# A change to a kernel

A Trainium2 kernel in Tile. Each change is traced through the code before it is run; then its result is given, and at the end why.

## The inputs

From the reference program:

~~~python
D_MODEL = 1024
BATCH = 1
SEQ = 256
DEPTH = 2
GRID_W = 64
N_META = 16
HEAD_DIM = 64
ATTN_HEADS = 8
ATTN_KV_HEADS = 2
ATTN_GROUP = ATTN_HEADS // ATTN_KV_HEADS
ATTN_WIDTH = ATTN_HEADS * HEAD_DIM
ATTN_KV_WIDTH = ATTN_KV_HEADS * HEAD_DIM
NA_HEADS = 8
NA_WIDTH = NA_HEADS * HEAD_DIM
NA_KH_MAX = 8
NA_KW = 16
Q_BLOCK = 128
ROPE_THETA = 10000.0
EPS = 1e-6
IN_SPLITS = (ATTN_WIDTH, ATTN_KV_WIDTH, ATTN_KV_WIDTH, ATTN_WIDTH,
             NA_WIDTH, NA_WIDTH, NA_WIDTH, NA_WIDTH, D_MODEL, D_MODEL)
IN_COLS = ATTN_WIDTH * 2 + ATTN_KV_WIDTH * 2 + NA_WIDTH * 4 + D_MODEL * 2
DEPTH_2 = 1
PLE_DIM = 256
D_FF = 2816
GLA_HEADS = 4
GLA_DK = 128
GLA_DV = 256
GLA_LOWRANK = 16
GLA_TAU = 16.0
GLA_CHUNK = 64
DSA_HEADS = 8
DSA_LATENT = 128
IDX_HEADS = 8
IDX_DIM = 64
TOPK_MAX = 256
REL_BUCKETS = 32
REL_MAX_DIST = 128
D_IN = sum(IN_SIZES)
_drawn_inputs = setup_inputs
def setup_inputs(seed=0):
    out = dict(first_inputs(seed))
    for name, value in second_inputs(seed + 1).items():
        if name != "x":
            out[name + "_2"] = value
    return out
def setup_inputs(seed=0):
    import zlib
    import numpy as np
    out = dict(_drawn_inputs(seed))
    spreads = {}
    factors = {'norm_g': 3.783,
     'q_norm_g': 8.0,
     'k_norm_g': 8.0,
     'na_rpb': 4.697,
     'gla_alpha_b_2': 4.781,
     'gla_out_norm_2': 3.929,
     'ckv_norm_2': 5.708,
     'ffn2_norm_2': 3.33,
     'ple_norm_2': 6.654}
    for name, (base, spread) in spreads.items():
        noise = np.random.default_rng([zlib.crc32(name.encode()), seed]).standard_normal(out[name].shape)
        drawn = base * np.exp(spread * noise) if base else spread * noise
        out[name] = __import__('jax').numpy.asarray(drawn.astype(out[name].dtype))
    for name, factor in factors.items():
        out[name] = (out[name] * factor).astype(out[name].dtype)
    return out
~~~

## The kernel

This version passes the check below. Parts that the changes do not touch are left out, as marked.

~~~python
from contextlib import ExitStack
from inspect import isgenerator
import numpy as np
import concourse.bass as bass
import concourse.tile as tile
from concourse import mybir
from concourse._compat import with_exitstack
F32 = mybir.dt.float32
F32R = mybir.dt.float32r
I32 = mybir.dt.int32
U8 = mybir.dt.uint8
AF = mybir.ActivationFunctionType
OP = mybir.AluOpType
# ... lines 14 to 16 left out
EPS = 1e-6
NEG = -1e30
TAKEN = -3e38
P = 128
NR = 256
NM = 16
NT = NR + NM
# ... lines 24 to 26 left out
AHEAD = 3
A_BUFS = 64
LEVELS = (64, 32, 16, 8, 4, 2, 1)
# ... lines 30 to 41 left out
def hybrid_kernel(ctx: ExitStack, tc: tile.TileContext, wst, xt, pt, gains, c0, c1, c2, lmaskc, alpha, relb, rpb, out):
    nc = tc.nc
    V, S, G, PE = nc.vector, nc.scalar, nc.gpsimd, nc.tensor
    sb = ctx.enter_context(tc.tile_pool(name="sb", bufs=1))
    ps = ctx.enter_context(tc.tile_pool(name="ps", bufs=1, space=PSUM))
# ... lines 47 to 52 left out
    def act(w=NT, dt=F32, p=P):
        assert w <= NT
        return sb.tile([P, NT], dt, tag="a", name=nm("a"), bufs=A_BUFS)[:p, :w]
    def til(shape, tag, bufs=1, dt=F32, pool=None):
        return (pool or sb).tile(shape, dt, tag=tag, name=nm(tag), bufs=bufs)
    def bank(tag):
        return ps.tile([P, 512], F32, tag=tag, name=nm(tag), bufs={"mm": 3, "at": 4, "st": 1}[tag])
    def view(ap, dims):
        return bass.AP(tensor=ap.tensor, offset=ap.offset, ap=[ap.ap[0]] + dims)
    def mm(o, l, r, start=True, stop=True):
        PE.matmul(o, l, r, start=start, stop=stop)
# ... lines 64 to 94 left out
    def flush():
        gs = []
        while pending and (pending[0][2] is None or pending[0][2]()):
            evac, b, _ = pending.pop(0)
# ... lines 99 to 120 left out
    def spawn(name, g):
        def run():
            yield from g
        s = (name, run())
        sides.append(s)
    def finish(*names):
        while any(n not in done for n in names) or pending:
            tick()
    def step(pe=None, p1=None, p2=None):
        for f in (pe, p1, p2):
            if f:
                f()
            yield
    def rest(n=1):
        for _ in range(3 * n):
# ... lines 136 to 154 left out
    def proj(acts, n, evac, need=None):
# ... lines 156 to 166 left out
    def split(x, scale, n=NT, pool=None):
# ... lines 168 to 173 left out
    def split_into(hl, x, scale):
        S.activation(hl[0], x, AF.Copy, scale=scale)
        V.scalar_tensor_tensor(hl[1], x, scale, hl[0].bitcast(F32), op0=OP.mult, op1=OP.subtract)
# ... lines 177 to 179 left out
        for _ in range(3):
# ... lines 181 to 192 left out
    class Norm:
# ... lines 194 to 196 left out
        def add(self, x):
            self.parts(x)
            self.squares(self.k - 1)
        def parts(self, x):
# ... lines 201 to 204 left out
        def squares(self, k):
            for i, g in enumerate((1.0,) if self.inner is None else (1.0, self.inner[:, k:k + 1])):
                sq = til([P, NT], "sq" if k else "sqacc", 2)[:, :self.n]
# ... lines 208 to 212 left out
        def ready(self):
            return self.rb is not None
        def stats(self, slack=1):
# ... lines 216 to 219 left out
            def pe():
                G.memset(v, 1.0)
                for j, acc in enumerate(self.accs):
                    for i in range(nt):
                        w = min(P, n - i * P)
                        mm(b[:w, 4 * j + i:4 * j + i + 1], acc[:, i * P:i * P + w], one_x)
# ... lines 226 to 242 left out
            def pe():
                bcast([self.rc[:, i:i + 1] for i in range(nt)], n, bb)
                if self.inner is not None:
                    bcast([self.outer[:, i:i + 1] for i in range(nt)], n, bb[:, 256:])
            def p1():
                rb = til([P, NT], "rb", 2)[:, :n]
# ... lines 249 to 256 left out
        V.tensor_tensor(z, b, rb, op=OP.mult)
        S.activation(t, z, AF.Tanh, scale=0.5)
        V.scalar_tensor_tensor(t, t, 1.0, z, op0=OP.add, op1=OP.mult)
        return t
    def gate(b, rb, n, t=None):
        t = act(n) if t is None else t
        V.tensor_tensor(t, b, rb, op=OP.mult)
        S.activation(t, t, AF.Tanh, scale=0.5)
        return t
# ... lines 266 to 272 left out
    q1 = b1.enter_context(tc.tile_pool(name="q1", bufs=1))
# ... lines 274 to 286 left out
    ptt = sb.tile([P, 2, NR], F32, tag="ptt", name="ptt")
    nc.sync.dma_start(ptt, pt)
    ident, avg = cns["ident"], cns["avg"]
    one_x, half_h, one_128, one_256, eps_x = avg[:, 0:1], avg[:, 1:3], avg[:, 3:4], avg[:, 4:5], avg[:, 5:6]
    norm = Norm(gn[:, G_NORM:], NT)
    for k, x in enumerate(xs):
        norm.parts(x)
        if k < 3:
            split_hi(0, *pieces[k])
            split_lo(0, *pieces[k])
# ... lines 297 to 306 stand in the diff
    for l in range(2):
        t = dr.tile([P, pitch], F32, name=f"rows{l}")
        rows.append(t)
    def rotations(l):
        r = []
        for j in range(2):
            cg, sg = til([P, NT], "rot", 4, pool=q1), til([P, NT], "rot", 4, pool=q1)
            c0 = G_QK + 4 * l + 2 * j
            G.tensor_scalar(cg, cns["cos"], gn[:, c0:c0 + 1], None, op0=OP.mult)
            G.tensor_scalar(sg, cns["sin"], gn[:, c0 + 1:c0 + 2], None, op0=OP.mult)
# ... lines 317 to 324 left out
    def load_bias(l, bl):
        for c in range(2):
            t = til([P, 8, 176], "bias", 2, pool=q1)
            bl.append(t)
            for kr in range(4):
                nc.sync.dma_start(t[:, :, 40 * kr:40 * kr + 40],
                                  bass.AP(tensor=rows[l].tensor, offset=rows[l].offset + kr * 79 + 39 - 8 * c,
                                          ap=[[pitch - 1, P], [316, 8], [1, 40]]))
                yield from step()
# ... lines 334 to 341 stand in the diff
        def p2():
# ... lines 343 to 356 stand in the diff
            S.activation(sq, b, AF.Square)
            V.tensor_tensor(r1, b, cg[:, :n], op=OP.mult)
            V.stream_shuffle(sh, b, mask=[(i + 16) % 32 for i in range(32)])
            V.tensor_tensor(sh, sh, sg[:, :n], op=OP.mult)
            V.tensor_tensor(r1, r1, sh, op=OP.add)
            return r1
        ksq = act()
        def ev_k(b):
            st8["kr"] = rope(b, NT, cgk, sgk, ksq)
        def ev_v(b):
            st8["vraw"] = act()
            S.activation(st8["vraw"], b, AF.Copy)
        proj(hl, NT, ev_k)
        proj(hl, NT, ev_v)
        qs, sqs = [], []
# ... lines 372 to 378 stand in the diff
            qs.append(rope(b, n, cgq, sgq, sq))
            sqs.append(sq)
            if meta_q:
                G.tensor_copy(qpack[:, t], qs[t][:, NR:NT])
                G.tensor_copy(spack[:, t], sq[:, NR:NT])
        for _ in range(4):
            proj(hl, n, ev_q)
        bias = []
        spawn(f"bias{l}", load_bias(l, bias))
        oa, ob, sza, szb = [], [], [], []
        def side_a():
            hm = til([P, 24], "hm", pool=q1)
            hs = til([P, 24], "hs", pool=q1)
            va = til([P, 3, P], "va", pool=q1)
            st = bank("st")
# ... lines 394 to 399 stand in the diff
                        mm(st[:, 10 * i + 2 + 2 * t:10 * i + 4 + 2 * t], sqs[t][:, i * P:(i + 1) * P], half_h)
                mm(st[:NM, 20:22], ksq[:, NR:NT], half_h)
                if meta_q:
                    for kv in range(2):
                        s = slice(64 * kv, 64 * kv + 64)
                        mm(st[s, 22:23], spack[s].rearrange("p t m -> p (t m)"), avg[s, 6:7], stop=False)
                        mm(st[s, 22:23], accm.rearrange("p t m -> p (t m)"), eps_x, start=False)
            def p1():
                V.scalar_tensor_tensor(hm[:, :20].rearrange("p (i h) -> p i h", i=2),
                                       view(v[:, 0:2], [[1, 2], [0, 10]]), EPS,
                                       st[:, :20].rearrange("p (i h) -> p i h", i=2), op0=OP.mult, op1=OP.add)
                V.scalar_tensor_tensor(hm[:NM, 20:22], v[:NM, 2:3].to_broadcast([NM, 2]), EPS, st[:NM, 20:22],
# ... lines 412 to 428 left out
            def p1():
                V.tensor_tensor(kT, st8["kr"], kb_[:, :NT], op=OP.mult)
                for i in range(3):
                    w = min(P, NT - i * P)
                    S.activation(va[:w, i], bv[:w, i * P:i * P + P], AF.Copy, scale=rc[:w, i:i + 1])
            yield from step(pe, p1)
            def soft(srcs, cols):
                mx = til([P, 4], "mx", 6)
                outs = [act() for _ in srcs]
                k = len(srcs)
                f1, p2 = softmax2(srcs, ([hs[:, c:c + 1] for c in cols], [mx[:, 2 + i:3 + i] for i in range(k)]), outs)
                def p1():
                    for i, (b, c) in enumerate(zip(srcs, cols)):
                        V.tensor_reduce(mx[:, i:i + 1], b, AX.X, OP.max, negate=True)
                        V.tensor_tensor(mx[:, 2 + i:3 + i], mx[:, i:i + 1], hs[:, c:c + 1], op=OP.mult)
                    f1()
# ... lines 445 to 448 left out
                def pe():
                    for kv in range(2):
                        s = slice(64 * kv, 64 * kv + 64)
                        mm(b[s, :NT], qpack[s].rearrange("p t m -> p (t m)"), kT[s])
# ... lines 453 to 457 left out
                def pe():
                    for i in range(3):
                        w = min(P, NT - i * P)
                        PE.transpose(b[:w, i * P:(i + 1) * P], prs["m"][0][:, i * P:i * P + w], ident)
                def p1():
                    V.tensor_copy(pt[:, :2].rearrange("p a b -> p (a b)"), b[:, :256])
                    V.tensor_copy(pt[:NM, 2], b[:NM, 256:384])
                return pe, p1
            def scores(g):
                t, kv = divmod(g, 2)
                s = slice(64 * kv, 64 * kv + 64)
                bs = [bank("at") for _ in range(2)]
                def pe():
                    for i in range(2):
                        mm(bs[i][:, :NT], qs[t][s, i * P:(i + 1) * P], kT[s])
                p1, p2, prs[g] = soft([b[:, :NT] for b in bs], [10 * i + 2 + 2 * t + kv for i in range(2)])
                return pe, p1, p2
            def turn(g):
                b, b3 = bank("at"), bank("at")
                pr = prs.pop(g)
                def pe():
                    for i in range(2):
                        for kt in range(2):
                            PE.transpose(b[:, kt * NR + i * P:kt * NR + (i + 1) * P], pr[i][:, kt * P:(kt + 1) * P],
                                         ident)
                        PE.transpose(b3[:NM, i * P:(i + 1) * P], pr[i][:, NR:NT], ident)
                def p1():
                    pt = pts[g] = til([P, 3, NR], "pta", 2, pool=q1)
                    S.activation(pt[:, 0], b[:, :NR], AF.Copy)
                    V.tensor_copy(pt[:, 1], b[:, NR:])
                    V.tensor_copy(pt[:NM, 2], b3[:NM, :NR])
                return pe, p1
            def outputs(t):
                o = bank("at")
                halves = [(slice(64 * kv, 64 * kv + 64), pts.pop(2 * t + kv)) for kv in range(2)]
# ... lines 493 to 503 left out
                def p1():
                    oz = act(n)
                    V.tensor_tensor(oz, o[:, :n], sza[t], op=OP.mult)
                    oa.append(split(oz, 0.5, n))
# ... lines 508 to 515 left out
        rb = lambda: norm.rb
# ... lines 517 to 525 left out
        def ev_kb(b):
# ... lines 527 to 536 left out
                def pe():
                    for c in range(2):
                        PE.transpose(b[:, c * P:(c + 1) * P], w[:, c, :P], ident)
                        PE.transpose(b[:48, 256 + c * P:256 + (c + 1) * P], w[:, c, P:], ident)
                def p1():
                    S.activation(vt[:, :2].rearrange("p a b -> p (a b)"), b[:, :256], AF.Copy)
                    S.activation(vt[:48, 2:].rearrange("p a b -> p (a b)"), b[:48, 256:], AF.Copy)
# ... lines 544 to 551 left out
        if meta_q:
            qm = til([P, 4, 32], "qm", pool=q1)
            G.memset(qm, 0.0)
        rb8 = til([P, NT], "rb8", 1, pool=q1)
        def ev_qb(b):
            t = len(qbs)
            if t == 0:
                V.tensor_scalar(rb8, norm.rb, 0.125, None, op0=OP.mult)
            q = act(NR)
            perm = [[32, 2], [64, 4], [1, 32]]
            V.tensor_tensor(q.rearrange("p (c r k) -> p c r k", c=2, r=4), view(b, perm), view(rb8, perm), op=OP.mult)
            qbs.append(q)
            if meta_q:
                for h in range(2):
# ... lines 566 to 572 stand in the diff
        for _ in range(4):
            proj(hl, n, ev_qb)
        def side_b():
            prs, pts = {}, {}
            def meta_scores():
                b = bank("at")
                mx = til([P, 4], "mxb", 6)
                pm = prs["m"] = act(NM)
                def pe():
                    for t in range(4):
                        mm(b[32 * t:32 * t + 32, :NM], qm[:, t], kws[t][:, 0, 160:])
                f1, p2 = softmax2([b[:, :NM]], ([1.0], [mx[:, 0:1]]), [pm])
                def p1():
                    V.tensor_reduce(mx[:, 0:1], b[:, :NM], AX.X, OP.max, negate=True)
                    f1()
# ... lines 588 to 593 left out
            def scores(g):
# ... lines 595 to 597 left out
                mx = til([P, 4], "mxb", 6)
                lg = til([P, 352], "lgb", 2, pool=q1)
                pr = prs[g] = [act(176) for _ in range(2)]
                def pe():
                    for c in range(2):
                        mm(b[:, 176 * c:176 * (c + 1)], qbs[t][s, c * P:(c + 1) * P], kws[t][s, c])
                f1, p2 = softmax2([lg[:, 176 * c:176 * (c + 1)] for c in range(2)],
                                  ([1.0, 1.0], [mx[:, 2:3], mx[:, 3:4]]), pr)
                def p1():
                    for c in range(2):
                        V.tensor_tensor_reduce(lg[:, 176 * c:176 * (c + 1)], b[:, 176 * c:176 * (c + 1)],
                                               bias[c][:, g], 1.0, TAKEN, OP.add, OP.max, mx[:, c:c + 1])
                    V.tensor_scalar(mx[:, 2:4], mx[:, 0:2], -1.0, None, op0=OP.mult)
                    f1()
                return pe, p1, p2
            def turn(g):
                b = bank("at")
                pr = prs.pop(g)
                def pe():
                    for c in range(2):
                        PE.transpose(b[:, c * P:(c + 1) * P], pr[c][:, :P], ident)
                        PE.transpose(b[:48, 256 + c * P:256 + (c + 1) * P], pr[c][:, P:], ident)
                def p1():
                    pt = pts[g] = til([P, 4, P], "ptb", 3, pool=q1)
                    S.activation(pt[:, :2].rearrange("p a b -> p (a b)"), b[:, :256], AF.Copy)
                    V.tensor_copy(pt[:48, 2:].rearrange("p a b -> p (a b)"), b[:48, 256:])
                return pe, p1
            def outputs(t):
                o = bank("at")
                halves = [(slice(64 * h, 64 * h + 64), pts.pop(2 * t + h)) for h in range(2)]
# ... lines 628 to 656 left out
        ga, gb, mix = [], [], []
        def gates(lst, k):
# ... lines 659 to 668 left out
        for j in range(8):
# ... lines 670 to 677 left out
            if j in (1, 3, 5):
                gates(gb, (0, 1, 0, 2, 0, 2)[j])
        finish()
        for j in range(8):
            def ev(b, j=j):
                x = act(n)
                V.tensor_tensor(x, b, norm.xs[j][:, :n], op=OP.add)
                nxt.add(x)
            proj(mix, n, ev)
        finish()
    nxt = Norm(gn[:, G_NORM + 8:], NT)
    layer(norm, 0, nxt)
# ... lines 690 to 703 stand in the diff
            def p2(k=k):
                x = act(NR)
                V.scalar_tensor_tensor(x, norm.xs[k], gn[:, G_FIN1 + k:G_FIN1 + k + 1], norm.orb,
                                       op0=OP.mult, op1=OP.mult)
# ... lines 708 to 715 stand in the diff
        q2 = fs.enter_context(tc.tile_pool(name=nm("q2"), bufs=1))
        hid, zs = [], []
        def ev_g(b):
            z = act(NR)
            V.tensor_tensor(z, b, norm.rb, op=OP.mult)
            S.activation(z, z, AF.Silu)
            zs.append(z)
        def ev_u(b):
            z = zs.pop(0)
            V.tensor_tensor(z, b, z, op=OP.mult)
            hid.append(split(z, 0.5, NR, q2))
# ... lines 727 to 729 left out
        for j in range(8):
            def ev(b, j=j):
                x = act(NR)
                V.tensor_tensor(x, b, norm.rb, op=OP.mult)
                V.tensor_tensor(x, x, norm.xs[j], op=OP.add)
                nxt.add(x)
            proj(hid, NR, ev)
        finish()
        fs.close()
    ffn(norm, nxt)
    norm, nxt = nxt, Norm(gn[:, G_FFN2:], NR)
    def mixer(norm, nxt):
        hl = norm.hl
        es = ExitStack()
        q3 = es.enter_context(tc.tile_pool(name="q3", bufs=1))
        ctxv = {}
        def small(shape, tag, bufs=1):
            return til(shape, tag, bufs, pool=q3)
        def big():
            return til([P, 4 * NR], "big", 10, pool=q3)
        spawn("mstats", norm.stats())
        load_consts("c2", c2, q3)
        tri, causal = cns["tri"], cns["causal"]
        al = small([P, 512], "al")
# ... lines 754 to 762 stand in the diff
            tb = small([8, 512], "tb")
            def pe():
                mm(b[:8], rel, cns["onehot"][:32])
# ... lines 766 to 779 left out
        halves = ((0, slice(0, P)), (1, slice(P, 384)))
        def ev_misc(b):
            rb = norm.rb
# ... lines 783 to 789 left out
        ls, ab, bd = big(), big(), big()
        def decays():
            st = bank("st")
            bs = [bank("at") for _ in range(2)]
            def pe():
                for i in range(2):
                    PE.transpose(st[:, 8 * i:8 * i + 8], gal[96:104, i * P:(i + 1) * P], ident[96:104, 96:104])
                for i in range(2):
                    mm(bs[i], gal[64:81, i * P:(i + 1) * P], al[64:81])
            def p1():
                V.scalar_tensor_tensor(iw, st[:, :16].rearrange("p (i h) -> p i h", i=2), 8.0 ** -0.5,
                                       view(norm.rc[:, 0:2], [[1, 2], [0, 8]]), op0=OP.mult, op1=OP.mult)
# ... lines 802 to 814 stand in the diff
                b = bank("at")
                def pe():
                    for j in range(2):
                        h = 2 * hp + j
                        o = b[:, j * NR:(j + 1) * NR]
                        mm(o, ls[:, h * P:(h + 1) * P], tri, stop=False)
                        mm(o[:, P:], ls[:, 512 + h * P:512 + (h + 1) * P], tri[:, :P], start=False)
                def p1():
                    S.activation(bd[:, hp * 512:(hp + 1) * 512], b, AF.Copy)
                yield from step(pe, p1)
# ... lines 825 to 829 left out
        def index():
            for t in range(4):
                while len(iqs) <= t:
                    yield from step()
                for h in range(2):
# ... lines 835 to 838 left out
                    def pe():
                        mm(b[:, :P], iq[s, :P], ik[s, :P])
                        mm(b[:, P:384], iq[s, P:], ik[s])
                    def p1():
                        S.activation(r, b[:, :384], AF.Relu, scale=0.125)
                    def p2():
# ... lines 845 to 849 left out
                def p1():
                    for i, w in halves:
                        m8 = small([P, 8], "m8", 2)
                        V.max(m8, sc[:, w])
                        V.match_replace(sc[:, w], m8, sc[:, w], TAKEN)
                yield from step(None, p1)
            am = ctxv["am"] = small([P, 384], "am")
            def p1():
                V.scalar_tensor_tensor(am[:, :P], sc[:, :P], -2e38, causal[:, P:], op0=OP.is_lt, op1=OP.mult)
                V.scalar_tensor_tensor(am[:, P:], sc[:, P:], -2e38, causal, op0=OP.is_lt, op1=OP.mult)
                V.tensor_scalar(am, am, -1.0, -NEG, op0=OP.add, op1=OP.mult)
# ... lines 861 to 866 left out
        def latent():
            st = bank("st")
            m = small([P, 2], "cm")
            def pe():
                for i in range(2):
                    mm(st[:, i:i + 1], csq[:, i * P:(i + 1) * P], one_128)
            def p1():
                V.scalar_tensor_tensor(m, norm.v[:, :2], EPS, st[:, :2], op0=OP.mult, op1=OP.add)
                ctxv["cr"] = rsqrt(m, 2, "c")
# ... lines 876 to 878 left out
            def pe():
                bcast([ctxv["cr"][:, 0:1], ctxv["cr"][:, 1:2]], NR, bb)
            def p1():
                V.scalar_tensor_tensor(ckT, craw, gn[:, G_CKV:G_CKV + 1], bb[:, :NR], op0=OP.mult, op1=OP.mult)
            yield from step(pe, p1)
            yield from rest()
            b = bank("at")
            def pe():
                for i in range(2):
                    PE.transpose(b[:, i * P:(i + 1) * P], ckT[:, i * P:(i + 1) * P], ident)
            def p1():
# ... lines 890 to 911 stand in the diff
                    for h in range(4):
                        mm(b[:, h * P:(h + 1) * P], ke[:, h * NR:h * NR + P], qe[:, h * NR + P:(h + 1) * NR])
                return pe, lambda: V.tensor_copy(sT[:, :, 1, :], b.rearrange("p (h t) -> p h t", h=4))
            def decay(m):
                nb = 4 * NR // (2 * m)
                bv, ev, qv, kv, qev, kev = [x.rearrange("p (n s m) -> p n s m", s=2, m=m)
                                            for x in (bd, e, gq, gk, qe, ke)]
                ref = bv[:, :, 0, m - 1:m].to_broadcast([P, nb, m])
                def p1():
                    V.tensor_tensor(ev[:, :, 1, :], bv[:, :, 1, :], ref, op=OP.subtract)
                    V.tensor_tensor(ev[:, :, 0, :], ref, bv[:, :, 0, :], op=OP.subtract)
                    S.activation(e, e, AF.Exp)
                def p2():
# ... lines 925 to 936 stand in the diff
        r2, s128 = small([P, 2], "r2"), small([P, 2], "s128")
        gv = [big() for _ in range(2)]
        od, dqs, sgr = [], [], []
        def dsa():
            prs, pts = {}, {}
            def scores(h):
                dq, am = dqs[h], ctxv["am"]
                th = toe[h // 4][:, (h % 4) * NR:(h % 4 + 1) * NR]
                b = bank("at")
                lg = small([P, 384], "lgd", 2)
                mx = small([P, 4], "mxd", 6)
                pr = prs[h] = [act(P), act(NR)]
# ... lines 949 to 955 stand in the diff
                                               op0=OP.mult, op1=OP.add)
                        V.tensor_tensor_reduce(lg[:, w], lg[:, w], am[:, w], 1.0, TAKEN, OP.add, OP.max, mx[:, i:i + 1])
                    V.tensor_scalar(mx[:, 2:4], mx[:, 0:2], -1.0, None, op0=OP.mult)
                    f1()
                return pe, p1, p2
            def turn(h):
                b = bank("at")
                pr = prs.pop(h)
                def pe():
                    PE.transpose(b[:, :P], pr[0], ident)
                    PE.transpose(b[:, P:256], pr[1][:, :P], ident)
                    PE.transpose(b[:, 256:384], pr[1][:, P:], ident)
                def p1():
                    pt = pts[h] = small([P, 384], "ptd", 2)
                    S.activation(pt, b[:, :384], AF.Copy)
                return pe, p1
            def outputs(h):
                b = bank("at")
                pt = pts.pop(h)
                def pe():
                    mm(b[:, :NR], ckN[:, 0], pt[:, :NR], stop=False)
                    mm(b[:, P:NR], ckN[:, 1], pt[:, NR:], start=False)
                return pe, lambda: od.append(split(b[:, :NR], 1.0, NR))
            ev = [(2 * h, lambda h=h: scores(h)) for h in range(8)]
            ev += [(5 + 2 * h, lambda h=h: outputs(h)) for h in range(8)]
            ev += [(3 + 2 * h, lambda h=h: turn(h)) for h in range(8)]
            yield from lane(ev)
        og = []
        def decayed():
            gos = [big() for _ in range(2)]
            sqs = []
            def outputs(h):
                b = bank("at")
                o = gos[h // 2][:, (h % 2) * 512:(h % 2 + 1) * 512]
                def pe():
                    for d in range(2):
                        s = slice(h * 256 + d * P, h * 256 + (d + 1) * P)
                        c = b[:, d * NR:(d + 1) * NR]
                        mm(c, gv[0][:, s], sT[:, h, 0:2].rearrange("p a t -> p (a t)"), stop=False)
                        mm(c[:, P:], gv[1][:, s], sT[:, h, 2], start=False)
                def p1():
                    sq = small([P, 512], "gsq")
                    a = act(NR)
                    S.activation(o, b, AF.Copy)
# ... lines 1000 to 1004 left out
            def stats():
                b = bank("st")
                def pe():
                    for h in range(4):
                        for i in range(2):
                            mm(b[:, 4 * i + h:4 * i + h + 1], sqs[h][:, i * P:(i + 1) * P], one_256)
                def p1():
                    V.scalar_tensor_tensor(gm.rearrange("p (i h) -> p i h", i=2), view(norm.v[:, :2], [[1, 2], [0, 4]]),
                                           EPS * 128.0, b[:, :8].rearrange("p (i h) -> p i h", i=2),
                                           op0=OP.mult, op1=OP.add)
                    ctxv["gr"] = rsqrt(gm, 8, "g")
                return pe, p1
            def scaled(h):
                b = bank("st")
                def pe():
                    g = ctxv["gr"]
                    bcast([g[:, h:h + 1], g[:, 4 + h:5 + h]], NR, b)
                def p(d):
                    j = 2 * h + d
                    o = gos[j // 4][:, (j % 4) * NR:(j % 4 + 1) * NR]
                    V.scalar_tensor_tensor(o, o, gn[:, G_GLA + j:G_GLA + j + 1], b[:, :NR], op0=OP.mult, op1=OP.mult)
                    V.tensor_tensor(o, o, sgr[j], op=OP.mult)
                    og.append(split(o, 0.5, NR))
                return pe, lambda: p(0), lambda: p(1)
            ev = [(h, lambda h=h: outputs(h)) for h in range(4)] + [(5, stats)]
            ev += [(7 + 2 * h, lambda h=h: scaled(h)) for h in range(4)]
            yield from lane(ev)
        for t in range(4):
            proj(hl, NR, ev_iq)
        V.tensor_tensor(r2, norm.rc[:, :2], norm.rc[:, :2], op=OP.mult)
        V.tensor_scalar(s128, norm.rc[:, :2], 128.0 ** -0.5, None, op0=OP.mult)
        proj(hl, NR, ev_dkv)
        proj(hl, NR, ev_misc)
        spawn("decays", decays())
        spawn("index", index())
        for h in range(4):
            proj(hl, NR, ev_copy(gk, h))
# ... lines 1042 to 1047 left out
        for cg in range(2):
            bs = [bank("mm") for _ in range(2)]
            for k in range(8):
# ... lines 1051 to 1057 left out
                if k == 7:
                    for i in range(2):
                        pending.append([lambda b, i=i, cg=cg: S.activation(gv[i][:, cg * 512:(cg + 1) * 512], b, AF.Copy,
                                                                           scale=r2[:, i:i + 1]), bs[i], None])
                used()
        def ev_dq(b):
            dq = act(NR)
            S.activation(dq, b, AF.Copy)
            dqs.append(dq)
        for j in range(8):
            proj(hl, NR, ev_dq)
            if j == 1:
                finish("index", "latent", "toe")
                spawn("dsa", dsa())
        for _ in range(8):
            proj(hl, NR, lambda b: sgr.append(silu2(b, norm.rb, NR)))
        finish("levels")
        spawn("decayed", decayed())
# ... lines 1076 to 1081 stand in the diff
                V.scalar_tensor_tensor(gs[j], gs[j], 1.0, b, op0=OP.add, op1=OP.mult)
# ... lines 1083 to 1091 stand in the diff
                V.tensor_tensor(g1[j], g1[j], m2s[j], op=OP.add)
                mix.append(split(g1[j], 0.5, NR))
            proj(og, NR, ev)
        finish()
        for j in range(8):
            def ev(b, j=j):
                x = act(NR)
                V.tensor_tensor(x, b, norm.xs[j], op=OP.add)
                nxt.add(x)
            proj(mix, NR, ev)
        finish()
        es.close()
    mixer(norm, nxt)
    norm, nxt = nxt, Norm(gn[:, G_PLE:], NR)
    spawn("fstats", norm.stats())
    ffn(norm, nxt)
    norm = nxt
# ... lines 1109 to 1139 stand in the diff
            o = til([P, 512], "fo", 4, pool=q4)
            if c:
                S.activation(o, turned[2 * i + c], AF.Copy, scale=r[:, i:i + 1])
            else:
# ... lines 1144 to 1146 left out
def _tiles(w):
    k, n = w.shape
    return w.reshape(k // P, P, n // P, P).transpose(1, 2, 0, 3).reshape(P, -1, P)
# ... lines 1150 to 1152 left out
def _pairs(w):
    return w.reshape(w.shape[0], 2, 4, 64).transpose(0, 2, 1, 3).reshape(w.shape[0], 512)
def _stream(a):
    parts = []
    for l in range(2):
        w = a["w_in"][l]
        off = np.cumsum([0, 512, 128, 128, 512, 512, 512, 512, 512, 1024, 1024])
        qa, ka, va, za, qb, kb, vb, zb, ga, gb = (w[:, off[i]:off[i + 1]] for i in range(10))
        parts += [_tiles(m) for m in (ka, va, _pairs(qa), kb, vb, qb, _pairs(za), zb, ga)]
        parts.append(_tiles(_pairs(a["w_o_attn"][l].T).T))
        tg, tn = _tiles(gb), _tiles(a["w_o_na"][l])
# ... lines 1164 to 1170 stand in the diff
        parts.append(np.concatenate([tg, tu], 2).reshape(P, -1, P))
        parts.append(_tiles(wo))
    ffn(a["ffn1_w_in_2"][0], a["ffn1_w_out_2"][0])
    w = a["mix_w_in_2"][0]
    off = np.cumsum([0, 512, 512, 1024, 1024, 16, 1024, 128, 512, 64, 8, 2048])
    gq, gk, gv, gr, ga, dq, dkv, iq, ik, iw, gates = (w[:, off[i]:off[i + 1]] for i in range(11))
    misc = np.zeros((1024, P), w.dtype)
    misc[:, :64], misc[:, 64:80], misc[:, 96:104] = ik, ga, iw
    for m in (iq, dkv, misc, gk, gq):
# ... lines 1180 to 1190 stand in the diff
    return np.ascontiguousarray(s.reshape(P, n // CH, CH * P).transpose(1, 0, 2))
def _gains(a):
    cols = [a["norm_g"][0], a["norm_g"][1], a["final_norm_g"], a["ffn1_norm_2"][0], a["mix_norm_2"][0],
            a["ffn2_norm_2"][0], a["ple_norm_2"][0], a["final_norm_2"], a["gla_out_norm_2"][0], a["ckv_norm_2"][0]]
    out = [c.reshape(-1, P).T for c in cols]
    swap = (np.arange(64) // 32) * 32 + (np.arange(64) + 16) % 32
    for l in range(2):
        for g in (a["q_norm_g"][l], a["k_norm_g"][l]):
            out += [np.tile(g, 2)[:, None], np.tile(g[swap], 2)[:, None]]
    return np.ascontiguousarray(np.concatenate(out, 1))
# ... lines 1201 to 1205 left out
def _consts():
    f = np.float32
    c = {"ident": np.eye(P, dtype=f)}
    t = np.arange(NR)
    row = np.concatenate([t // 64, np.zeros(NM)]).astype(f)
    col = np.concatenate([t % 64, np.zeros(NM)]).astype(f)
    inv = (f(10000.0) ** (-np.arange(0, 32, 2, dtype=f) / f(32.0))).astype(f)
    ang_r, ang_c = row[:, None] * inv[None], col[:, None] * inv[None]
    ang = np.concatenate([ang_r, ang_r, ang_c, ang_c], 1)
# ... lines 1215 to 1221 stand in the diff
        for q in range(P):
            qc = 32 * h + q % 32
            s = min(max(qc - 8, 0), 48) - 24 * h
            m[q, h, :, s:s + 16] = 0.0
    c["winmask"] = m.reshape(P, 320)
    d = 255 - np.arange(512)
    dd = np.maximum(d, 0)
    ratio = np.maximum(dd, 1).astype(f) / f(16)
    large = 16 + (np.log(ratio) / f(np.log(8.0)) * f(16)).astype(np.int32)
    bucket = np.where(dd < 16, dd, np.minimum(large, 31))
    oh = np.zeros((P, 512))
    oh[bucket, np.arange(512)] = 1.0
    c["onehot"] = oh
    avg = np.zeros((P, 8))
    avg[:, 0] = 1.0 / 1024
    avg[:64, 1] = avg[64:, 2] = 1.0 / 64
# ... lines 1238 to 1245 stand in the diff
def _arrays(a):
    x = np.concatenate([a["x"][0], a["meta_tokens"]], 0)
    return {
        "wst": _stream(a),
        "xt": np.ascontiguousarray(x.T.reshape(8, P, NT).transpose(1, 0, 2)),
        "pt": np.ascontiguousarray(a["p_2"][0, 0].T.reshape(2, P, NR).transpose(1, 0, 2)),
        "gains": _gains(a),
        **_consts(),
        "alpha": np.ascontiguousarray(np.concatenate([a["gla_alpha_w_2"][0], a["gla_alpha_b_2"]], 0)),
# ... lines 1255 to 1270 left out
~~~

## The check

Each version is built for the chip and then run in the instruction-level simulator with its race detector on. The run must end, and the outputs must be finite and agree with the reference within bounds. A version can fail by a data race, a semaphore race, a deadlock, NaN or inf, wrong values, a read of memory that it has not written, or a refusal by the build. The simulator fills memory that was never written with NaN and refuses most reads of bytes that still belong to an earlier tile. Tile gives a tile its slot at its first write; tiles of one tag take their slots in the order in which the code first writes them, while other ready work may be reordered; a deadlock over slots is found when the kernel is built.

## Change 1, to the kernel above

~~~diff
--- before.py
+++ after.py
@@ -297,10 +297,6 @@
     for c in range(1, AHEAD):
         split_hi(c)
         split_lo(c)
-        for k in range(4 * c - 4, 4 * c):
-            norm.squares(k)
-    for k in range(4 * AHEAD - 4, 8):
-        norm.squares(k)
     RW = 8 * 4 * 79
     pitch = RW + 32
     rows = []
@@ -334,8 +330,8 @@
             m = cns["winmask"][:, 160 * c:160 * c + 160]
             G.tensor_tensor(t[:, :, :160], t[:, :, :160], view(m, [[0, 8], [1, 160]]), op=OP.add)
             G.memset(t[:, :, 160:], 0.0)
-    def softmax2(srcs, scales, outs, rows=P):
-        su = til([P, 4], "su", 6)[:rows]
+    def softmax2(srcs, scales, outs, eng=None):
+        su = til([P, 4], "su", 6)
         def p1():
             for i, (src, scale, bias) in enumerate(zip(srcs, *scales)):
                 S.activation(outs[i], src, AF.Exp, bias=bias, scale=scale, accum_out=su[:, i:i + 1])
@@ -343,14 +339,21 @@
             n = len(srcs)
             V.reciprocal(su[:, 2:2 + n], su[:, 0:n])
             for i, o in enumerate(outs):
-                V.tensor_scalar(o, o, su[:, 2 + i:3 + i], None, op0=OP.mult)
+                if eng is S:
+                    S.activation(o, o, AF.Copy, scale=su[:, 2 + i:3 + i])
+                else:
+                    V.tensor_scalar(o, o, su[:, 2 + i:3 + i], None, op0=OP.mult)
         return p1, p2
     def layer(norm, l, nxt):
         meta_q = l == 0
         n = NT if meta_q else NR
-        hl, acc = norm.hl, norm.accs[0]
+        hl = norm.hl
         (cgq, sgq), (cgk, sgk) = rotations(l)
-        spawn(f"stats{l}", norm.stats())
+        def first():
+            for k in range(0, 8, 2):
+                yield from step(None, None, lambda: (norm.squares(k), norm.squares(k + 1)))
+            yield from norm.stats()
+        spawn(f"stats{l}", norm.stats() if l else first())
         st8 = {}
         def rope(b, n, cg, sg, sq):
             r1, sh = act(n), act(n)
@@ -372,7 +375,6 @@
         if meta_q:
             accm = til([P, 4, NM], "accm", pool=q1)
             qpack, spack = til([P, 4, NM], "qpack", pool=q1), til([P, 4, NM], "spack", pool=q1)
-            G.tensor_copy(accm, view(acc[:, NR:NT], [[0, 4], [1, NM]]))
         def ev_q(b):
             t = len(qs)
             sq = act(n)
@@ -394,6 +396,8 @@
             v, rc = norm.v, norm.rc
             def pe():
                 G.memset(hm, 1.0)
+                if meta_q:
+                    G.tensor_copy(accm, view(norm.accs[0][:, NR:NT], [[0, 4], [1, NM]]))
                 for i in range(2):
                     mm(st[:, 10 * i:10 * i + 2], ksq[:, i * P:(i + 1) * P], half_h)
                     for t in range(4):
@@ -566,7 +570,7 @@
                     s = slice(64 * h, 64 * h + 64)
                     V.tensor_tensor(qm[s, t, NM * h:NM * h + NM], b[s, NR:NT], rb8[s, NR:NT], op=OP.mult)
         for _ in range(4):
-            proj(hl, NT, ev_kb)
+            proj(hl, NT, ev_kb, norm.ready)
         spawn(f"vt{l}", vt_side())
         for _ in range(4):
             proj(hl, NT, ev_vb)
@@ -690,14 +694,10 @@
     g2 = sb.tile([P, 8], F32, name="g2")
     G.tensor_tensor(g2, gn[:, G_FIN1:G_FIN1 + 8], gn[:, G_FFN1:G_FFN1 + 8], op=OP.mult)
     norm, nxt = nxt, Norm(g2, NR, gn[:, G_FIN1:])
-    phl = [split(ptt[:, k], 1.0, NR) for k in range(2)]
+    phl = [split(ptt[:, k], 0.5, NR) for k in range(2)]
     layer(norm, 1, nxt)
     b1.close()
     norm, nxt = nxt, Norm(gn[:, G_MIX:], NR)
-    qp = ctx.enter_context(tc.tile_pool(name="qp", bufs=1))
-    pproj = qp.tile([P, 8, NR], F32, tag="pproj", name="pproj")
-    for j in range(4):
-        proj(phl, NR, lambda b, j=j: S.activation(pproj[:, j], b, AF.Copy, scale=0.5))
     def normed():
         yield from norm.stats()
         for k in range(8):
@@ -708,8 +708,6 @@
                 norm.xs[k] = x
             yield from step(None, None, p2)
     spawn("fin1", normed())
-    for j in range(4, 8):
-        proj(phl, NR, lambda b, j=j: S.activation(pproj[:, j], b, AF.Copy, scale=0.5))
     def ffn(norm, nxt):
         hl = norm.hl
         fs = ExitStack()
@@ -754,9 +752,9 @@
         nc.sync.dma_start(al[64:81], alpha)
         rel = small([32, 8], "rel")
         nc.sync.dma_start(rel, relb)
-        lf = big()
+        lf = act(6 * 32)
         nc.sync.dma_start(lf, lmaskc.rearrange("p l t -> p (l t)"))
-        lmask = til([P, 8, P], "lmask", dt=U8, pool=q3)
+        lmask = til([P, 6, 32], "lmask", dt=U8, pool=q3)
         toe = [big() for _ in range(2)]
         def toeplitz():
             b = bank("at")
@@ -802,13 +800,13 @@
                 for i in range(2):
                     w = slice(i * 512, (i + 1) * 512)
                     S.activation(ab[:, w], bs[i], AF.Abs)
-                    V.tensor_scalar(ls[:, w], bs[i], 0.0, None, op0=OP.min)
+                    S.activation(ls[:, w], bs[i], AF.Relu, scale=-1.0)
             yield from step(pe, p1)
             def p1():
                 S.activation(ab, ab, AF.Exp, scale=-1.0)
                 S.activation(ab, ab, AF.Ln, bias=1.0)
             def p2():
-                V.tensor_tensor(ls, ls, ab, op=OP.subtract)
+                V.tensor_tensor(ls, ls, ab, op=OP.add)
             yield from step(None, p1, p2)
             yield from rest()
             for hp in range(2):
@@ -890,22 +888,38 @@
                 S.activation(ckN.rearrange("p a b -> p (a b)"), b[:, :NR], AF.Copy)
             yield from step(pe, p1)
         gk, gq = big(), big()
-        sT = small([P, 4, 3, P], "sT")
+        sT, s32 = small([P, 4, 3, P], "sT"), act(256)
         def levels():
             qe, ke, e = big(), big(), big()
+            def blocks(m):
+                b = bank("at")
+                def pe():
+                    for s0 in range(0, P, 2 * m):
+                        for i in range(8):
+                            mm(b[s0:s0 + m, i * m:(i + 1) * m], ke[:, i * P + s0:i * P + s0 + m],
+                               qe[:, i * P + s0 + m:i * P + s0 + 2 * m])
+                def p1():
+                    for s0 in range(0, P, 2 * m):
+                        S.activation(view(sT[s0:s0 + m, 0, 0, s0 + m:], [[3 * P, 4], [2 * P, 2], [1, m]]),
+                                     b[s0:s0 + m, :8 * m].rearrange("p (h c t) -> p h c t", h=4, c=2), AF.Copy)
+                return pe, p1
             def product(i, a, c):
-                bs = [bank("at") for _ in range(2)]
-                def pe():
-                    for hp in range(2):
-                        for j in range(4):
-                            o = hp * 512 + j * P
-                            mm(bs[hp][:, j * P:(j + 1) * P], c[:, o:o + P], a[:, o:o + P])
-                def p1():
-                    for hp in range(2):
-                        V.copy_predicated(view(sT[:, 2 * hp], [[3 * P, 2], [2 * P, 2], [1, P]]),
-                                          view(lmask[:, i], [[0, 2], [0, 2], [1, P]]),
-                                          bs[hp].rearrange("p (j c t) -> p j c t", j=2, c=2))
+                b = bank("at")
+                def pe():
+                    for s0 in range(0, P, 32):
+                        for j in range(8):
+                            o = j * P + s0
+                            mm(b[s0:s0 + 32, j * 32:(j + 1) * 32], c[:, o:o + 32], a[:, o:o + 32])
+                def p1():
+                    V.copy_predicated(s32.rearrange("p (j t) -> p j t", j=8), view(lmask[:, i], [[0, 8], [1, 32]]),
+                                      b[:, :256].rearrange("p (j t) -> p j t", j=8))
                 return pe, p1
+            def diagonal():
+                def p1():
+                    for s0 in range(0, P, 32):
+                        S.activation(view(sT[s0:s0 + 32, 0, 0, s0:], [[3 * P, 4], [2 * P, 2], [1, 32]]),
+                                     s32[s0:s0 + 32].rearrange("p (h c t) -> p h c t", h=4, c=2), AF.Copy)
+                return None, p1
             def across():
                 b = bank("at")
                 def pe():
@@ -925,12 +939,13 @@
                     V.tensor_tensor(qev[:, :, 1, :], qv[:, :, 1, :], ev[:, :, 1, :], op=OP.mult)
                     V.tensor_tensor(kev[:, :, 0, :], kv[:, :, 0, :], ev[:, :, 0, :], op=OP.mult)
                 return None, p1, p2
-            for a in (sT, qe, ke):
+            for a in (sT, s32, qe, ke):
                 G.memset(a, 0.0)
-            ev = [(0, lambda: product(7, gq, gk))]
+            ev = [(0, lambda: product(5, gq, gk)), (25, diagonal)]
             for i, m in enumerate((128,) + LEVELS):
                 ev.append((3 * i, lambda m=m: decay(m)))
-                ev.append((3 * i + 2, across if m == 128 else lambda i=i: product(i - 1, qe, ke)))
+                ev.append((3 * i + 2, across if m == 128 else (lambda m=m: blocks(m)) if m > 16 else
+                           lambda i=i: product(i - 3, qe, ke)))
             yield from lane(ev)
         def ev_copy(dst, h):
             return lambda b: S.activation(dst[:, h * NR:(h + 1) * NR], b, AF.Copy)
@@ -949,7 +964,7 @@
                 def pe():
                     mm(b[:, :P], dq[:, :P], ckT[:, :P])
                     mm(b[:, P:384], dq[:, P:], ckT)
-                f1, p2 = softmax2([lg[:, w] for _, w in halves], ([1.0, 1.0], [mx[:, 2:3], mx[:, 3:4]]), pr)
+                f1, p2 = softmax2([lg[:, w] for _, w in halves], ([1.0, 1.0], [mx[:, 2:3], mx[:, 3:4]]), pr, S)
                 def p1():
                     for i, w in halves:
                         V.scalar_tensor_tensor(lg[:, w], b[:, w], s128[:, i:i + 1], th[:, P:] if i == 0 else th,
@@ -1076,6 +1091,9 @@
         gs, m2s = [], []
         for j in range(8):
             proj(hl, NR, lambda b: gs.append(gate(b, norm.rb, NR)))
+        g1, mix = [], []
+        for j in range(8):
+            proj(hl, NR, lambda b: g1.append(gate(b, norm.rb, NR)))
         finish("dsa")
         for j in range(8):
             def ev(b, j=j):
@@ -1083,9 +1101,6 @@
                 m2s.append(gs[j])
             proj(od, NR, ev)
         finish("decayed")
-        mix, g1 = [], []
-        for j in range(8):
-            proj(hl, NR, lambda b: g1.append(gate(b, norm.rb, NR)))
         for j in range(8):
             def ev(b, j=j):
                 V.scalar_tensor_tensor(g1[j], g1[j], 1.0, b, op0=OP.add, op1=OP.mult)
@@ -1109,31 +1124,35 @@
     spawn("plestats", norm.stats())
     turned = [bank("at") for _ in range(4)]
     q4 = ctx.enter_context(tc.tile_pool(name="q4", bufs=1))
-    k, st = [0], []
+    ts, acc = [], []
+    def ev_gate(b):
+        ts.append(gate(b, norm.rb, NR))
     def ev(b):
-        j, k[0] = k[0], k[0] + 1
-        t, sq = gate(b, norm.rb, NR), act(NR)
-        V.scalar_tensor_tensor(t, t, 1.0, pproj[:, j], op0=OP.add, op1=OP.mult)
+        j = len(acc)
+        t, sq = ts[j], act(NR)
+        V.scalar_tensor_tensor(t, t, 1.0, b, op0=OP.add, op1=OP.mult)
         V.tensor_tensor(t, t, norm.xs[j], op=OP.add)
         S.activation(sq, t, AF.Square)
         V.tensor_scalar(t, t, gn[:, G_FIN2 + j:G_FIN2 + j + 1], None, op0=OP.mult)
+        if j:
+            V.tensor_tensor(sq, sq, acc[-1], op=OP.add)
+        acc.append(sq)
         def turn():
             yield from rest()
             def pe():
-                if j == 0:
-                    st.extend([bank("st"), bank("mm")])
-                for i in range(2):
-                    mm(st[i][:, :1], sq[:, i * P:(i + 1) * P], one_x, start=j == 0, stop=j == 7)
                 for i in range(2):
                     PE.transpose(turned[2 * i + j // 4][:, j % 4 * P:(j % 4 + 1) * P], t[:, i * P:(i + 1) * P], ident)
             yield from step(pe)
         spawn(f"turn{j}", turn())
     for j in range(8):
-        proj(norm.hl, NR, ev, norm.ready)
-    finish(*[f"turn{j}" for j in range(8)])
+        proj(norm.hl, NR, ev_gate, norm.ready)
+        proj(phl, NR, ev)
+    finish("turn7")
+    st = bank("st")
+    for i in range(2):
+        mm(st[:, i:i + 1], acc[-1][:, i * P:(i + 1) * P], one_x)
     v = til([P, 2], "fv")
-    for i in range(2):
-        V.tensor_scalar(v[:, i:i + 1], st[i][:, :1], EPS, None, op0=OP.add)
+    V.tensor_scalar(v, st[:, :2], EPS, None, op0=OP.add)
     r = rsqrt(v, 2, "c")
     for i in range(2):
         for c in range(2):
@@ -1164,7 +1183,6 @@
         for i, (j0, j1) in enumerate(((0, 3), (3, 4), (4, 6), (6, 8))):
             parts += [tg[:, 8 * j0:8 * j1], tn[:, 8 * i:8 * i + 8]]
         parts.append(_tiles(a["w_out"][l]))
-    parts.append(_tiles(a["ple_w_proj_2"][0]))
     def ffn(wi, wo):
         g, u = wi[:, :2816], wi[:, 2816:]
         tg, tu = _tiles(g).reshape(P, 22, 8, P), _tiles(u).reshape(P, 22, 8, P)
@@ -1180,11 +1198,11 @@
         parts.append(_tiles(m))
     parts += [_wide(gv[:, :512]), _wide(gv[:, 512:])]
     parts += [_tiles(dq), _tiles(gr)]
-    for g, n in ((gates[:, 1024:], "dsa_w_out_2"), (gates[:, :1024], "gla_w_out_2")):
-        parts += [_tiles(g), _tiles(a[n][0])]
+    parts += [_tiles(m) for m in (gates[:, 1024:], gates[:, :1024], a["dsa_w_out_2"][0], a["gla_w_out_2"][0])]
     parts.append(_tiles(a["mix_w_out_2"][0]))
     ffn(a["ffn2_w_in_2"][0], a["ffn2_w_out_2"][0])
-    parts.append(_tiles(a["ple_w_gate_2"][0]))
+    tg, tp = _tiles(a["ple_w_gate_2"][0]).reshape(P, 8, 8, P), _tiles(a["ple_w_proj_2"][0]).reshape(P, 8, 2, P)
+    parts.append(np.concatenate([tg, tp], 2).reshape(P, -1, P))
     s = np.concatenate(parts, 1)
     n = s.shape[1]
     assert n % CH == 0
@@ -1215,7 +1233,7 @@
     sign = np.concatenate([-np.ones(16), np.ones(16)] * 2).astype(f)
     c["cos"] = np.tile(np.cos(ang).T, (2, 1))
     c["sin"] = np.tile((np.sin(ang) * sign[None]).T, (2, 1))
-    c["tri"] = (np.arange(P)[:, None] <= np.arange(256)[None]) / 16.0
+    c["tri"] = (np.arange(P)[:, None] <= np.arange(256)[None]) / -16.0
     c["causal"] = np.arange(256)[None] <= P + np.arange(P)[:, None]
     m = np.full((P, 2, 4, 40), NEG)
     for h in range(2):
@@ -1238,8 +1256,8 @@
     avg[:, 3], avg[:, 4], avg[:, 5], avg[:, 6] = 1.0 / 128, 1.0 / 256, EPS / 1024, 1.0 / 64
     c["avg"] = avg
     out = {k: np.ascontiguousarray(np.concatenate([c[n].astype(f) for n, _ in l], 1)) for k, l in _W.items()}
-    s_, t_ = np.arange(P)[:, None], np.arange(P)[None]
-    lm = [(s_ // (2 * w) == t_ // (2 * w)) & (s_ % (2 * w) < w) & (t_ % (2 * w) >= w) for w in LEVELS]
+    s_, t_ = np.arange(P)[:, None] % 32, np.arange(32)[None]
+    lm = [(s_ // (2 * w) == t_ // (2 * w)) & (s_ % (2 * w) < w) & (t_ % (2 * w) >= w) for w in LEVELS[2:]]
     lm.append(s_ == t_)
     out["lmask"] = np.ascontiguousarray(np.stack(lm, 1).astype(f))
     return out
~~~

### Trace

1. Hunks in order.
 - Preamble: the `norm.squares` calls for layer 0 are removed.
 - `softmax2`: `rows` becomes `eng`, with an optional ScalarE scaling.
 - `layer`: the squares move into the side `first()`, and the read of `accs[0]` for `accm` moves into `side_a`'s `pe`.
 - `ev_kb` gains the need `norm.ready`.
 - `phl` takes scale 0.5. `pproj`, pool `qp` and its 8 projections go.
 - `lf` becomes `act(192)` (tag "a"), and `lmask` becomes [P,6,32].
 - `decays`: the sign of `ls` flips. `s32 = act(256)` is new.
 - `levels`: new `blocks`, a reshaped `product`, and `diagonal`.
 - dsa softmax gets `eng=S`.
 - The `g1` gates move before `finish("dsa")`.
 - The PLE tail now has `ev_gate`, `ev` and one `st` bank. `phl` is read there.
 - Host side: stream order, `tri`, masks.

2. `first()`: does the lambda see the wrong `k`? `step` calls its third function before the generator resumes the `for`, so k is 0, 2, 4, 6 in turn. Then `norm.stats()` reads `accs`. `squares` still has `norm.xs`. `accm` is written in `side_a`'s `pe` before the matmul that reads it, and that side already takes `norm.v`. The point where `side_a` is spawned is left out.

3. `ev_kb` with `norm.ready`: `flush` stops at a pending head whose test is false, while `tick` goes on driving the sides. The last projection of the old PLE used the same test. Nothing in the printed lines makes stats depend on `ev_kb`.

4. Signs in `decays`: `Relu(-x)` is -min(x,0). Adding ln(1+exp(-|x|)) gives -logsigmoid(x). `tri` is now divided by -16, so the product in `bd` is unchanged. Both matmuls with `ls` use `tri`.

5. `blocks(64)`: s0 = 0 only. Eight matmuls write b[0:64, 64i:64i+64], 512 columns, one bank. `blocks(32)`: s0 = 0 and 64, 256 columns. Each is a single start/stop matmul on disjoint columns, so clearing has_written bits hurts no accumulation. The copy goes to sT columns s0+m..s0+2m, with h step 384 and c step 256. Chunk i = 2h+c matches the layout of `ke`. Rows and columns agree.

6. `product`: outputs start at partitions 0, 32, 64, 96, legal column tiles, and `meta_scores` already writes 32-row outputs at 96. LEVELS[2:] has five masks plus the diagonal as index 5. In the loop, i=3 (m=16) gives product(0) and i=7 gives product(4), while `product(5, gq, gk)` is the diagonal. `copy_predicated` has one PSUM input. `s32` is memset before use. `diagonal` at slot 25 follows the last product at 23, and its 32x32 blocks do not overlap those of `blocks`.

7. Stream order in the mixer: gates[1024:], gates[:1024], dsa_out, gla_out. The code consumes gs, g1, od, og. These match. In the tail, 8 gate tiles then 2 projection tiles per j match `concatenate([tg, tp], 2)`. The scale 0.5 in `phl` replaces the one at evacuation.

8. Tail: `ts[j]` exists before `ev` j, since pending is popped in order. `acc[-1]` is the running sum of squares. The two `st` columns are separate single matmuls. `finish("turn7")` comes after every earlier turn was spawned with equal length. This closes.

9. Tag "a" has 64 slots (`A_BUFS`), and two changes lengthen lives there. `phl` is two splits. `split_into` indexes `hl[0]` and `hl[1]` as separate tensors, so a split is two tiles. The body of `split` is left out, but `act` takes a `dt`, and a split given `q2` is the exception, so splits without a pool are taken here as "a" tiles. Previously the last `phl` read was just after layer 1. Now it is the PLE tail, so 4 slots are held through the whole mixer.

10. How many slots are live in the mixer during the gates? `norm.xs` holds 8 (read in the last projection) and `norm.hl` 16 (read by every gate projection). In the old order, with both lanes finished: 8 + 16 + od 16 + og 16 + gs 8 = 64. That just fits. Then `proj(od, NR, ev)` released od's 16 before g1 took 8: 8+16+16+8+8 = 56.

11. In the new order g1 comes before `proj(od...)`. With both lanes finished by the end of gs: 8 + 16 + 4 + 16 + 16 + 8 = 68, already above 64, and g1 still asks for 8 more.

12. Could hl be released in time? `hl` is free only when the last g1 projection has run on TensorE. That projection needs an "mm" bank, and there are three, so at least g1[0..4] must be evacuated first. Each `gate` evacuation writes a fresh `act` tile. So 5 g1 tiles must get slots while hl's 16 are held: fixed 8+16+4+8+5 = 41, leaving 23.

13. What must fit in the 23? Per head, od and dqs hold 8 (no dsa output yet) up to 16. sgr holds 8 before `scaled`, og 16 after (silu2's first lines are left out, but its result persists per j). With dsa emitted the need is 16 + 8 = 24 even with no og, and 32 with all of og. Only if dsa has lagged would it fit.

14. Has dsa lagged? It is spawned after the second dq projection. Its lane ends near slot 19, about 60 phases at three per slot. Before g1 come 6 dq, 8 sgr and 8 gs projections of eight k trips each, 176 trips. `tick` and `lane` are left out, but if a trip drives one phase, both dsa and decayed (last slot 13) are emitted before g1. Even with the sides sharing trips, dsa is well advanced.

15. Who would break the wait? od is released by the dsa_out projections, which follow g1 on TensorE. og is released later still, gs at the output gates, phl in the tail. First writes of a tag keep code order, so no later tile can pass. The gate waits for a slot, the bank waits for the gate, TensorE waits for the bank, and the slots wait for TensorE: a cycle over slots, found at build.

16. `lf` and `s32` each add a short-lived "a" tile earlier. `qp` frees 8 KiB and `lmask` shrinks, so space is not the trouble.

17. Weighing: the arithmetic, stream order and operands hold. The slot demand of 65 to 76 against 64, from moving g1 ahead of od's release and keeping phl alive, is certain if splits take "a" slots and dsa is emitted by then. The forecast is a deadlock at build, with doubt from the unseen `split` and `tick`.

Verdict before the run: it deadlocks (chance of passing: 30 in 100).

### Result

The version deadlocked.

~~~text
DeadlockException: Deadlock detected!
Tile wraw_1967_10571 (needed by I-10572, InstDMACopy from kernel.py::71) is waiting for a slot of tag 'wraw' of pool 'sb' (bufs=4); all of that tag's slots are held by wraw_1939_10411, wraw_1944_10445, wraw_1952_10488, wraw_1959_10528.
Tile a_1965_10566 (needed by I-10568, InstTensorScalarPtr from kernel.py::176) is waiting for a slot of tag 'a' of pool 'sb' (bufs=64); all of that tag's slots are held by a_1441_7554, a_1442_7557, a_1443_7558, a_1455_7654, a_1456_7657, a_1457_7658, a_1469_7755, a_1470_7758, a_1471_7759, a_1479_7825, a_1480_7828, a_1481_7829, a_1494_7927, a_1495_7930, a_1496_7931, a_1508_8028, a_1509_8031, a_1510_8032, a_1522_8129, a_1523_8132, a_1524_8133, a_1532_8199, a_1533_8202, a_1534_8203, a_1773_9553, a_1774_9554, a_1797_9692, a_1798_9693, a_1819_9796, a_1820_9800, a_1821_9801, a_1835_9879, a_1843_9933, [cut]
Tile st_1976_10638 (needed by I-10639, InstMatmult from kernel.py::190) is waiting for a slot of tag 'st' of pool 'ps' (bufs=1); all of that tag's slots are held by st_1961_10555.
If the tiles on a line above must be live at the same time, raise bufs= for their tag or give some of them another tag.
  line 1284, in kernel: with tile.TileContext(nc) as tc:
~~~

## Trying a fix

Steps 9 to 15 found it: a_1965, a `split` tile, wants one of 64 tag 'a' slots; wraw_1967 and st_1976 wait behind. The early g1 gates and likely `phl` overfill the tag. Place g1 in idle 'big' slots and split `ptt` at the tail, keeping the new order.

~~~diff
--- before.py
+++ after.py
@@ -695,5 +695,4 @@
     G.tensor_tensor(g2, gn[:, G_FIN1:G_FIN1 + 8], gn[:, G_FFN1:G_FFN1 + 8], op=OP.mult)
     norm, nxt = nxt, Norm(g2, NR, gn[:, G_FIN1:])
-    phl = [split(ptt[:, k], 0.5, NR) for k in range(2)]
     layer(norm, 1, nxt)
     b1.close()
@@ -1093,6 +1092,7 @@
             proj(hl, NR, lambda b: gs.append(gate(b, norm.rb, NR)))
         g1, mix = [], []
+        gt = [big() for _ in range(2)]
         for j in range(8):
-            proj(hl, NR, lambda b: g1.append(gate(b, norm.rb, NR)))
+            proj(hl, NR, lambda b, j=j: g1.append(gate(b, norm.rb, NR, gt[j // 4][:, (j % 4) * NR:(j % 4 + 1) * NR])))
         finish("dsa")
         for j in range(8):
@@ -1125,4 +1125,5 @@
     turned = [bank("at") for _ in range(4)]
     q4 = ctx.enter_context(tc.tile_pool(name="q4", bufs=1))
+    phl = [split(ptt[:, k], 0.5, NR) for k in range(2)]
     ts, acc = [], []
     def ev_gate(b):
~~~

Tag 'a' then ends at 8 xs + 16 hl + 16 od + 16 og + 8 gs = 64, which fits exactly. Tag 'big' needs toe 2, gv 2, gos 2 and gt 2, 8 of its 10, once levels has finished. No pool grows. The risks are an unseen holder of either tag, since 'a' has no margin, and a numerical or race fault hidden by the deadlock. Chance of passing: 73 in 100.

The patched version passed the check.

The pass confirms that the slot deadlock is gone. It was not run on a chip. The patch cures the fault and keeps `g1` ahead of `finish("dsa")`. It gives up the early `ptt` splits, which now stand just before the tail's projections, and two "big" slots. Neither move was tested alone; by the count, one alone leaves 68 or 72. The "a" total of 64 also rests on the left-out `split`.

## Why change 1 failed

Tiles of one tag are first written in code order, so a producer placed ahead of the projection that releases its tag's tiles must fit beside all of them when that projection cannot run until the producer's tiles are written. The order of first writes is in the check's own description of Tile; the need for room follows from it together with the three "mm" banks of step 12, which `proj(od, NR, ev)` takes after the `g1` gates. Before the change, `proj(od, NR, ev)` came before the `g1` gates and let go of `od`, and the last read of `phl` came before the mixer.

On a chip. The build stops while the instructions are being ordered, so no program exists and nothing reaches a chip.

The trace in hindsight. Steps 11 to 15 decided it: 68 and then 76 against 64. Step 15 has a wrong link: "The gate waits for a slot, the bank waits for the gate". The message instead names a split tile as the "a" waiter, with an `st` bank and `wraw`; it names no `mm` bank. The other recounted sums hold: 64, 56, 68, 41, 176, the 64 and the 68 taken with both lanes finished. Step 5 is loose on one point: in `blocks(32)` the matmuls of `s0` 0 and 64 write the same columns, in different 32-partition quadrants, so its conclusion stands.

Steps 9 and 13 rested on the left-out body of `split` and the left-out first lines of `silu2`, step 14 on `tick` and `lane`. The result bears out that splits use tag "a"; that `og` was being written when slots ran out is likely, from the `st` waiter. The printed part of the list shows no `phl`; the list is cut, and the patched version moved `phl` and `g1` together, so the share of `phl` stays open.

To carry over. When a producer moves ahead of the consumer that frees a shared tag's tiles, or the last read of such tiles moves later, add up every tile of that tag live at the new point, side generators included, and compare with `bufs`, since first writes keep code order.
